# A change to a kernel

A Trainium2 kernel in raw Bass. Each change is traced through the code before it is run; then its result is given, and at the end why.

## The inputs

From the reference program:

~~~python
D_MODEL = 1024
BATCH = 1
SEQ = 512
DEPTH = 2
DEC_BATCH = 8
DEC_SEQ = 1
PAST_LEN = 2048
PAGE_SIZE = 128
N_A_LAYERS = DEPTH // 2
N_B_LAYERS = DEPTH - N_A_LAYERS
GROUP_CH = 16
N_GROUPS = D_MODEL // GROUP_CH
STATE_P = 64
DT_MIN = 0.001
DT_MAX = 0.1
N_HEADS = 16
HEAD_NOPE = 64
HEAD_ROPE = 32
HEAD_V = 64
KV_RANK = 256
Q_RANK = 384
ROPE_BASE = 10000.0
Q_BLOCK = 128
D_FF = 2816
FFN_RES = 0.5
EPS = 1e-6
NEG_BIG = -1e30
kernel_name = "yoco_s5_mla_macaron_step"
~~~

The reference program's inputs, by name, type and shape:

~~~text
x_prompt: float32 [1, 512, 1024]
x_sample: float32 [8, 1, 1024]
state_s5_re: float32 [1, 8, 64, 64]
state_s5_im: float32 [1, 8, 64, 64]
cache_ckv: float32 [160, 128, 256]
cache_kpe: float32 [160, 128, 32]
page_table: int32 [8, 16]
ffn_norm: float32 [2, 2, 1024]
ffn_w_gate: float32 [2, 2, 1024, 2816]
ffn_w_up: float32 [2, 2, 1024, 2816]
ffn_w_down: float32 [2, 2, 2816, 1024]
mix_norm: float32 [2, 1024]
s5_a_re: float32 [1, 64, 64]
s5_a_im: float32 [1, 64, 64]
s5_log_dt: float32 [1, 64]
s5_b_re: float32 [1, 64, 64, 16]
s5_b_im: float32 [1, 64, 64, 16]
s5_c_re: float32 [1, 64, 16, 64]
s5_c_im: float32 [1, 64, 16, 64]
s5_d: float32 [1, 1024]
s5_w_glu_v: float32 [1, 1024, 1024]
s5_w_glu_g: float32 [1, 1024, 1024]
mla_w_dq: float32 [1, 1024, 384]
mla_q_norm: float32 [1, 384]
mla_w_uq: float32 [1, 384, 16, 96]
mla_qn_norm: float32 [1, 64]
mla_qr_norm: float32 [1, 32]
mla_w_o: float32 [1, 1024, 1024]
kv_in_norm: float32 [1024]
kv_w_dkv: float32 [1024, 288]
kv_c_norm: float32 [256]
kv_kpe_norm: float32 [32]
kv_w_uk: float32 [256, 16, 64]
kv_w_uv: float32 [256, 16, 64]
~~~

## The kernel

This version passes the check below. Parts that the changes do not touch are left out, as marked.

~~~python
import math
from contextlib import ExitStack
import numpy as np
import concourse.bass as bass
from concourse import mybir
# ... lines 6 to 11 stand in the diff
P = 128
D = 1024
KD = D // P
SEQ = 512
NB = 8
TOK = SEQ + NB
# ... lines 18 to 21 left out
HF = NF // 2
EPS = 1e-6
NG = 64
GC = 16
NS = 64
# ... lines 27 to 30 left out
QP = 4
NPAIR = NG // 2
NH = 16
DN = 64
DR = 32
DQ = DN + DR
DV = 64
R = 256
RT = R // P
QR = 384
QT = QR // P
# ... lines 42 to 46 left out
SCALE = float(DQ) ** -0.5
HP = 32
# ... lines 49 to 54 left out
C_ID, C_MASK, C_ROT, C_BD = 0, 128, 256, 384
C_COS, C_SIN = 512, 512 + TOK
C_ST = C_SIN + TOK
C_PAR = C_ST + 64
C_IND = C_PAR + 2
C_INR = C_IND + HP + 2 * (NH // 2 - 1)
C_S32 = C_INR + HP + 4 * (NH // 4 - 1)
# ... lines 62 to 69 stand in the diff
XQ = 48
INV2PI = 1.0 / (2.0 * math.pi)
MAGIC = 12582912.0
TWO_PI = (6.28125, 0.0019350051879882812, 3.01991598e-07)
# ... lines 74 to 100 left out
class Slots:
# ... lines 102 to 104 left out
        self.at = {}
    def add(self, name, nk, dmas=1):
        self.at.setdefault(name, len(self.nk))
        self.nk.append(nk)
        self.dmas.append(dmas)
    def arrived(self, n):
        return 16 * sum(self.dmas[m] for m in range(n % 2, n + 1, 2))
def plan():
    s = Slots()
    def ffn(name):
        for _ in range(2 * NF):
            s.add(name, KD)
        for _ in range(2 * KD):
            s.add(name + "d", HF)
    ffn("ffn00")
    for _ in range(2 * KD):
        s.add("glu", KD)
    ffn("ffn01")
    s.add("kv", KD)
    s.add("kv", KD)
    s.add("kv", KD, 4)
    ffn("ffn10")
    for _ in range(QT):
# ... lines 128 to 135 stand in the diff
    return s
class Chain:
    def __init__(self, eng, sem):
        self.eng, self.sem, self.n = eng, sem, 0
    def __call__(self, ins):
        self.n = self.n + 1
        ins.then_inc(self.sem, 1)
        self.eng.wait_ge(self.sem, self.n)
def yoco_step(nc, inp, out):
    slots = plan()
    total = len(slots.nk)
    at = slots.at
    ctx = ExitStack()
    with ctx:
        def take(scope, *tensors):
            return [scope.enter_context(nc.sbuf_tensor(*t)) for t in tensors]
        def sem(name):
            return ctx.enter_context(nc.semaphore(name))
# ... lines 154 to 157 left out
        xh, xl = take(ctx, ("xh", [P, KD, TOK], F32R), ("xl", [P, KD, TOK], F32R))
        x, sq, ta, tb, cst, gain, cT, kpT, ones, epsc, sd, rstd, rstc, rbc = take(
# ... lines 160 to 163 left out
        raw = take(ctx, *[(f"raw{j}", [P, HF * P], F32) for j in range(2)])
# ... lines 165 to 190 left out
        with ExitStack() as s:
            qlat, qpe, snew = take(s, ("qlat", [P, RT, NB, HP], F32), ("qpe", [P, NB, 4, HP], F32),
                                   ("snew", [NB, NB, HP], F32))
            with ExitStack() as m:
                qq, chh, chl = take(m, ("qq", [P, NQT, TOK], F32), ("chh", [P, RT, TOK], F32R),
                                    ("chl", [P, RT, TOK], F32R))
                with ExitStack() as a:
                    cqf, cqh, cql, qsq, uk, ukT = take(
# ... lines 199 to 208 stand in the diff
                    ("cbT", [P, RT, PAST], F32), ("kbT", [P, 4, P], F32), ("mb", [P, NB], F32), ("nmb", [P, NB], F32),
                    ("lb", [P, NB], F32), ("pb", [P, KB], F32), ("pbT", [P, NQ, P], F32), ("ob", [P, NB, R], F32),
                    ("mrow", [NB, NQ, HP], F32), ("lrow", [NB, NQ, HP], F32), ("grow1", [NB, HP], F32),
                    ("nrow", [NB, HP], F32), ("trow", [NB, HP], F32), ("own_s", [NB, HP], F32), ("own_w", [NB, NB, HP], F32))
        ps = ctx.enter_context(nc.psum_tensor("ps", [P, 8, 512], F32))
        xsm = tb[:, 0, 0:2 * NPAIR * NB].rearrange("p (r n b) -> p r n b", r=2, n=NPAIR)
        nwt, wsel = (tb[:, i, 0:NB * HP].rearrange("p (b h) -> p b h", b=NB) for i in range(2))
        def prm(j, n=1):
            src, j = (cT[0:NG].rearrange("p r t -> p (r t)"), j) if j < 16 else (kpT[0:NG, :], j - 16)
# ... lines 218 to 223 left out
        ident = cst[:, C_ID:C_ID + P]
        cosT, sinT = cst[:, C_COS:C_COS + TOK], cst[:, C_SIN:C_SIN + TOK]
        w_in = [sem("w_in0"), sem("w_in1")]
        w_hi, w_lo, w_used = sem("w_hi"), sem("w_lo"), sem("w_used")
        x_in = [sem(f"x_in{j}") for j in range(5)]
        c_in, g_in, p_in, g_zero, filled = sem("c_in"), sem("g_in"), sem("p_in"), sem("g_zero"), sem("filled")
        id_in, gf_in, x_free = sem("ident_in"), sem("ffn_gain_in"), sem("x_free")
        g_tr, g_rdy, x_tr, x_upd, sq_rdy, ss_done = (sem(n) for n in ("g_tr", "g_rdy", "x_tr", "x_upd", "sq_rdy", "ss_done"))
        std_rdy, rstd_rdy, rb_rdy = sem("std_rdy"), sem("rstd_rdy"), sem("rb_rdy")
        xn_rdy, xh_rdy, xl_rdy = sem("xn_rdy"), sem("xh_rdy"), sem("xl_rdy")
        f_sig, f_g, f_u, f_t, f_h, f_hi, f_lo, g_sig = (sem(n) for n in ("f_sig", "f_g", "f_u", "f_t", "f_h", "f_hi", "f_lo", "g_sig"))
        m_zero, d_o2, t_in, s_cz, s_ue, s_uz = sem("mla_zero"), sem("dec_o_head"), sem("trig_in"), sem("s5_ct_zero"), sem("s5_u_blocks"), sem("s5_u_zero")
        s_cpi, s_lam = sem("s5_cp_im"), sem("s5_lam_done")
        dch, ach, gch = sem("dch"), sem("ach"), sem("gch")
        pa, pd, pe_p = sem("par_act"), sem("par_dve"), sem("par_pe")
        s_in, s_tr, s_u, s_z, s_be, s_mu, s_e, s_ev, s_bb, s_bp, s_wb, s_x, s_xe = (sem("s5_" + n) for n in (
            "in", "tr", "u", "zero", "be", "mu", "lam", "lam_sb", "bb", "bp", "wb", "x", "x_sb"))
        s_sn, s_cp, s_ctp, s_ct, s_kp, s_k, s_yp, s_y1, s_y2, s_y3, s_y4 = (sem("s5_" + n) for n in (
            "sample", "cp", "ct_ps", "ct", "k_ps", "k", "y_ps", "y", "y_sq", "y_arg", "y_sig"))
# ... lines 243 to 254 stand in the diff
                                      "logw", "w", "w_norm", "w_ps", "lat_ps", "fin", "of", "oh", "ol"))
        y_tr, y_sb, y_out = sem("y_tr"), sem("y_sb"), sem("y_out")
        UPD = {"load": 0, "ffn00": 8, "glu": 16, "ffn01": 24, "ffn10": 32, "wo": 40, "ffn11": 48}
        SQ = {"load": 0, "ffn00": 8, "glu": 16, "ffn01": 24, "c": 32, "kp": 34, "ffn10": 35, "dq": 43, "wo": 46}
        HID = {"ffn00": 0, "ffn01": NF, "ffn10": 2 * NF, "ffn11": 3 * NF}
        NORM = {"ffn00": 1, "s5": 2, "ffn01": 3, "kv": 4, "ckv": 5, "mla": 6, "dq": 7, "ffn11": 8}
        GEN = {"ffn00": 0, "glu": 8, "ffn01": 16, "kv": 24, "ffn10": 32, "mla": 40, "ffn11": XQ + QT}
        GAIN = {"ffn00": G_FFN[0][0], "s5": G_MIX[0], "ffn01": G_FFN[0][1], "kv": G_KV, "ffn10": G_FFN[1][0],
                "mla": G_MIX[1], "ffn11": G_FFN[1][1]}
        NEXT = {"ffn01": "kv", "ffn10": "mla"}
        XN = {"glu": 0, "dq": KD}
# ... lines 266 to 272 stand in the diff
            return ps[0:rows, b:b + 2, 0:HALF]
        def pieces(cuts, size=QTR):
            got = []
            for t in range(-(-TOK // size)):
                a, e = t * size, min(t * size + size, TOK)
                for n, (lo, hi) in enumerate(cuts):
# ... lines 279 to 281 left out
        HALVES, SPLIT = pieces([(0, HALF), (HALF, TOK)]), pieces([(0, SEQ), (SEQ, TOK)])
        def query_cols(par):
            def part(first, width, at_):
                def of_(buf, as_read=False):
                    rows = buf[par][:, 0:QT * 4 * DQ].rearrange("p (k m) -> p k m", k=QT)
                    if as_read:
# ... lines 288 to 294 stand in the diff
                         for g in range(first, past)]
                if free is not None:
                    eng.wait_ge(*free)
                for g, page in zip(range(first, past), found):
# ... lines 299 to 304 stand in the diff
            nb = NCH // NBK
            def advance(dst, src, k, w):
                both = [tmp[:, i, 0:2 * n * w].rearrange("p (r n b) -> p r n b", r=2, n=n) for i in range(2)]
                for i in range(2):
                    got = tt(both[i], mu[:, k, 2 * i:2 * i + 2, lo:hi].unsqueeze(3).to_broadcast([P, 2, n, w]),
                             src[:, i:i + 1, :, :].to_broadcast([P, 2, n, w]), ALU.mult)
# ... lines 311 to 325 left out
        def _(sp):
            sp.dma_start(xsin[:, :], inp["x_sample"][:, 0, :]).then_inc(x_in[4], 16)
# ... lines 328 to 334 left out
            def ffn(name):
                b, (l, h) = at[name], LAYER[name]
                par = b % 2
                gate = inp["ffn_w_gate"][l, h].rearrange("(k p) f -> p k f", p=P)
                up = inp["ffn_w_up"][l, h].rearrange("(k p) f -> p k f", p=P)
                down = inp["ffn_w_down"][l, h].rearrange("(k p) f -> p k f", p=P)
# ... lines 341 to 364 left out
            for r, nm_ in enumerate(("re", "im")):
                sp.dma_start(bnat[:, r, :, :], inp[f"s5_b_{nm_}"][0].rearrange("(n h) p c -> (h p) n c", h=2)).then_inc(s_in, 16)
                sp.dma_start(cz[:, r, :, :], inp[f"s5_c_{nm_}"][0].rearrange("(t g) c p -> (g c) t p", g=8)).then_inc(s_in, 16)
# ... lines 368 to 377 left out
            sp.wait_ge(w_lo, KV + 1)
            for j in range(4):
                sp.dma_start(raw[(KV + 2) % 2][:, 0:KD * P].rearrange("p (k r m) -> p k r m", k=KD, r=4)[:, :, j, :],
                             dkv[:, :, R:R + DR]).then_inc(w_in[(KV + 2) % 2], 16)
            ffn("ffn10")
            dq = inp["mla_w_dq"][0].rearrange("(k p) f -> p k f", p=P)
            for j in range(QT):
                load(DQ0 + j, (DQ0 + j) % 2, dq[:, :, j * P:j * P + P], KD)
            uq = inp["mla_w_uq"][0].rearrange("(k p) h d -> p k (h d)", p=P)
            for j in range(2):
                load(UQ0 + j, (UQ0 + j) % 2, uq[:, :, j * 4 * DQ:(j + 1) * 4 * DQ], QT, 4 * DQ)
            sp.wait_ge(w_used, DQ0)
            sp.dma_start(uk[:, :, :], inp["kv_w_uk"].rearrange("(t p) h d -> p t (h d)", p=P)).then_inc(l_in, 16)
            for j in range(2, NH // 4):
# ... lines 392 to 408 stand in the diff
            sp.wait_ge(d_pt, 16)
            pages = page_loader(sp, d_in, 0, SP_PG)
            pages(0, 0, (a_ol, NH // 2))
            pages(1, 1)
            sp.dma_start(uv[:, :, :], uvd).then_inc(d_uv, 16)
            with sp.Fori(1, NB // 2) as i:
# ... lines 415 to 420 left out
            sp.wait_ge(y_sb, KD // 2)
            sp.dma_start(out[0][0].rearrange("(t p) d -> p t d", p=P)[:, :, 0:512], yo[:, :, 0:512]).then_inc(y_out, 16)
            sp.dma_start(out[1][:, 0, 0:512], yso[:, 0:512]).then_inc(y_out, 16)
            sp.wait_ge(y_sb, KD)
            sp.dma_start(out[0][0].rearrange("(t p) d -> p t d", p=P)[:, :, 512:1024], yo[:, :, 512:1024]).then_inc(y_out, 16)
            sp.dma_start(out[1][:, 0, 512:1024], yso[:, 512:1024]).then_inc(y_out, 16)
            sp.wait_ge(y_out, 64)
            sp.wait_ge(k_out, 64)
            sp.wait_ge(s_fo, 96)
        @block.scalar
        def _(act):
# ... lines 432 to 449 left out
            def his(n, width=None):
                hi(n, n % 2, width)
# ... lines 452 to 457 left out
            def hi_loop(n0, i, step, size):
                par_ = n0 % 2
# ... lines 460 to 467 left out
            def std(tick, width, n):
# ... lines 469 to 487 left out
            def ffn(name):
# ... lines 489 to 529 left out
                def updated(d, tick, par_, upd):
# ... lines 531 to 533 left out
                    src = x[:, d, :] if isinstance(d, int) else x[:, bass.ds(d, 1), :].rearrange("p a t -> p (a t)")
# ... lines 535 to 595 left out
            def out_matrices(t):
# ... lines 597 to 599 left out
                src = ps[0:NS, 3:8, :].rearrange("p b (k q h c) -> p (b k) q h c", k=4, q=QP, h=2)
                for h in range(2):
                    rows = slice(NS * h, NS * h + NS)
# ... lines 603 to 664 left out
            for i in range(NQT):
                g, m = divmod(i, 3)
                if m == 2:
                    act.wait_ge(w_used, UQ0 + g + 1)
                else:
                    act.wait_ge(q_p, 2 * g + m + 1)
                if i >= 2:
                    act.wait_ge(q_ss, i - 1)
                tile = NH // 2 + g if m == 2 else 2 * g + m
                run(halves(qq[:, tile, :]), banks(2 * (i % 2)), ACT.Copy)
                run(halves(qsq[:, i % 2, :]), banks(2 * (i % 2)), ACT.Square).then_inc(q_ev, 1)
# ... lines 676 to 679 left out
            act.wait_ge(q_ss, NQT)
            run(sd[:, 0:QTR], ps[:, 4, 0:QTR], ACT.Sqrt, bias=epsc[:, 0:1]).then_inc(q_sd, 1)
            for i in range(NH // 2):
                act.wait_ge(l_tr, i + 1)
                run(ukT[:, i, :, :], ps[:, i % 2, 0:RT * P].rearrange("p (t m) -> p t m", t=RT), ACT.Copy).then_inc(l_ev, 1)
            act.wait_ge(l_q, 1)
            act.wait_ge(m_zero, 1)
            for h in range(2):
                for r in range(RT):
                    last = run(qlat[:, r, :, h:NH:2], ps[:, 2 + h, r * NH // 2 * NB:(r + 1) * NH // 2 * NB].rearrange("p (i b) -> p b i", b=NB), ACT.Copy)
# ... lines 690 to 739 stand in the diff
                    if q < 8:
                        run(cbT[:, q // 4, (q % 4) * 512:(q % 4) * 512 + 512], ps[:, q % 2, :], ACT.Copy).then_inc(d_ta, 1)
                    else:
                        run(kbT[:, :, :], ps[:, 0, :].rearrange("p (g k) -> p g k", g=4), ACT.Copy).then_inc(d_ta, 1)
            turned(0)
            for b in range(NB):
# ... lines 746 to 748 left out
                run(pb[:, :], ps[:, 2 + b % 2, :], ACT.Exp, bias=nmb[:, b:b + 1], scale=SCALE, accum_out=lb[:, b:b + 1]).then_inc(d_e, 1)
                act.wait_ge(d_o, b + 1)
                run(ob[:, b, :], ps[:, 5 + b % 2, 0:R], ACT.Copy).then_inc(d_oe, 1)
                if b + 1 < NB:
                    turned(b + 1)
            act.wait_ge(d_w, 1)
            run(mrow[:, :, :], mrow[:, :, :], ACT.Exp, scale=SCALE)
# ... lines 756 to 762 stand in the diff
                else:
                    high_freed("ffn11", "wo")
                    act.wait_ge(x_upd, UPD["wo"] + KD)
                    high("ffn11", d)
                square(SQ["wo"] + d, (SQ["wo"] + d) % 2, x[:, d, :], (x_upd, UPD["wo"] + d + 1))
            ffn("ffn11")
        @block.vector
        def _(dve):
            own = Chain(dve, dch)
            V = nc.vector
            tt, stt, ts, copy = V.tensor_tensor, V.scalar_tensor_tensor, V.tensor_scalar, V.tensor_copy
            def lo(n, par_, width=None):
# ... lines 775 to 778 left out
                tt(wl[par_][:, 0:size], raw[par_][:, 0:size], wh[par_][:, 0:size], ALU.subtract).then_inc(w_lo, 1)
            def los(n, width=None):
                lo(n, n % 2, width)
            def los_q(n):
# ... lines 783 to 785 left out
                last.then_inc(w_lo, 1)
            def lo_loop(n0, i, step, size):
                par_ = n0 % 2
# ... lines 789 to 936 left out
            def blocks(t):
                if t >= 2:
                    dve.wait_ge(s_x, t - 1)
                for q in range(QP):
                    rows = slice(32 * q, 32 * q + 32)
# ... lines 942 to 948 left out
            for t in range(KD):
# ... lines 950 to 955 left out
                q0, q1 = (pr[:, r, 0:2 * NS].rearrange("p (r s) -> p r s", r=2) for r in range(2))
# ... lines 957 to 1070 left out
            for k in range(RT):
                dve.wait_ge(k_ch, k + 1)
                tt(chl[:, k, :], cT[:, k, :], chh[:, k, :], ALU.subtract).then_inc(k_cl, 1)
# ... lines 1074 to 1078 left out
            dve.wait_ge(q_sd, 1)
            V.reciprocal(rstc[:, 0:QTR], sd[:, 0:QTR]).then_inc(q_rs, 1)
            def rope(n):
                tile = Q_ORDER[n]
                dve.wait_ge(q_n, n + 1)
                if n >= 1:
                    dve.wait_ge(q_rdy, n)
                tt(ta[:, 0, :], qq[:, tile, :], cosT, ALU.mult)
                dve.wait_ge(q_rot, n + 1)
                own(tt(halves(tb[:, 0, :]), halves(sinT), banks(2 * (n % 2)), ALU.mult))
                tt(qq[:, tile, :], ta[:, 0, :], tb[:, 0, :], ALU.add).then_inc(q_rdy, 1)
            for n, tile in enumerate(Q_ORDER):
                dve.wait_ge(q_rb, n + 1)
                gq = G_QR if n < NH // 4 else G_QN
                stt(halves(qq[:, tile, :]), halves(qq[:, tile, :]), gain[:, gq:gq + 1], banks(4 + 2 * (n % 2)), ALU.mult, ALU.mult).then_inc(q_n, 1)
                if 1 <= n <= NH // 4:
                    rope(n - 1)
            dve.wait_ge(m_zero, 1)
# ... lines 1097 to 1164 stand in the diff
                    copy(cbT[:, q // 4, (q % 4) * 512:(q % 4) * 512 + 512], ps[:, q % 2, :]).then_inc(d_td, 1)
            turned(0)
            for b in range(NB):
                dve.wait_ge(d_s, b + 1)
                own(V.tensor_reduce(mb[:, b:b + 1], ps[:, 2 + b % 2, :], AX.X, ALU.max))
                ts(nmb[:, b:b + 1], mb[:, b:b + 1], -SCALE, None, ALU.mult).then_inc(d_m, 1)
# ... lines 1171 to 1173 left out
                copy(pbT[:, :, :], ps[:, 4, :].rearrange("p (m q) -> p m q", m=NQ)).then_inc(d_pe, 1)
# ... lines 1175 to 1186 left out
            tt(mrow[:, :, :], mrow[:, :, :], grow1[:, :].unsqueeze(1).to_broadcast([NB, NQ, HP]), ALU.subtract).then_inc(d_w, 1)
# ... lines 1188 to 1208 left out
            dve.wait_ge(d_o2, 1)
            for h in range(2):
                last = copy(of[DV * h:DV * h + DV, :, :],
                            ps[DV * h:DV * h + DV, 0, 0:NH * NB].rearrange("p (n b h) -> p n b h", n=NH // 2, b=NB)[:, :, :, h])
# ... lines 1213 to 1219 stand in the diff
                else:
                    dve.wait_ge(x_upd, UPD["wo"] + d)
                    for k in range(KD - 1):
                        low("ffn11", k, GEN["ffn11"] + k)
                dve.wait_ge(w_used, WO0 + d + 1)
                tt(halves(x[:, d, :]), halves(x[:, d, :]), banks(2 * (d % 2)), ALU.add).then_inc(x_upd, 1)
            dve.wait_ge(x_upd, UPD["wo"] + KD)
# ... lines 1227 to 1229 left out
        def _(pe):
            mm = nc.tensor.matmul
            def product(n, par_, nk, srcs, bank, width=P, ready=None, first=True, last=True, free=False, each=None):
                h_, l_, k0 = srcs
                pe.wait_ge(w_lo, n + 1)
# ... lines 1235 to 1248 left out
            X = (xh, xl, 0)
            def turn(dst, src, rows=P):
                return nc.tensor.transpose(dst, src, ident[0:rows, 0:rows])
# ... lines 1252 to 1281 left out
            def ffn(name):
                b, F, U, S, G = at[name], HID[name], UPD[name], SQ.get(name), GEN[name]
# ... lines 1284 to 1322 left out
                def down(d, n, j, prev=None):
# ... lines 1324 to 1437 left out
            def turn_out(t):
# ... lines 1439 to 1445 left out
                for k in range(2 * L + 4):
                    j, r = divmod(k, 2)
                    if j == 0:
                        src = cz[:, r, t, :]
                    elif j <= L:
                        src = cp[:, t % 2, r, (j - 1) * NS:j * NS]
                    else:
                        src = bz[:, t, r, :]
# ... lines 1454 to 1535 left out
            def mean_squares(i):
                g, m = divmod(i, 3)
                at_ = C_INR + 4 * (NH // 4 - 1 - g) if m == 2 else C_IND + 2 * (NH // 2 - 1 - 2 * g - m)
# ... lines 1539 to 1565 left out
            for n, tile in enumerate(Q_ORDER):
                if n >= 2:
                    pe.wait_ge(q_n, n - 1)
# ... lines 1569 to 1574 left out
                got.then_inc(q_rb, 1)
                if 1 <= n <= NH // 4:
                    rotated(n - 1)
            pe.wait_ge(q_n, NQT)
            pe.wait_ge(q_rdy, NH // 4)
            for r in range(RT):
                for i in range(NH // 2):
                    c = (r * (NH // 2) + i) * NB
                    for h in range(2):
                        got = mm(ps[:, 2 + h, c:c + NB], ukT[DN * h:DN * h + DN, i, r, :], qq[DN * h:DN * h + DN, i, SEQ:TOK],
                                 start=True, stop=True, skip_group_check=True)
# ... lines 1586 to 1588 left out
            for r in range(RT):
                mm(ps[0:NB, 3, 0:NB * HP], cT[:, r, SEQ:TOK], qlat[:, r, :, :].rearrange("p b h -> p (b h)"), start=r == 0, stop=False)
            got = mm(ps[0:NB, 3, 0:NB * HP], kpT[0:DR, SEQ:TOK], qpe[0:DR, :, 0, :], start=False, stop=True)
# ... lines 1592 to 1665 stand in the diff
                pe.wait_ge(d_kin[j], (b // 2 + 1) * 2 * 16 * (NPG - SP_PG))
                for q in range(9):
                    before = (5 if q % 2 == 0 else 4) * b + q // 2
                    if before:
                        pe.wait_ge(d_td if q % 2 else d_ta, before)
                    for s in range(4):
                        if q < 8:
                            src = cb[:, j, 4 * (q % 4) + s, (q // 4) * P:(q // 4) * P + P]
                        else:
                            src = kb[:, j, 4 * s:4 * s + 4, :].rearrange("p g e -> p (g e)")
# ... lines 1676 to 1739 left out
        def _(pool):
            own = Chain(pool, gch)
            G = nc.gpsimd
# ... lines 1743 to 1746 left out
            rows = [(0, 32, inp["ffn_norm"].rearrange("l s (k p) -> (l s k) p", p=P)),
# ... lines 1748 to 1791 left out
            for r in range(2):
                for h in range(2):
                    rows = slice(NS * h, NS * h + NS)
# ... lines 1795 to 1823 left out
            T(sn[:, :, :, :], sn[:, :, :, :], xsm[:, :, :, :], ALU.add).then_inc(s_sn, 1)
            pool.wait_ge(s_sn, 2)
            G.memset(ct[:, :, :, :, :], 0.0)
            G.memset(bt[:, :, :, :], 0.0).then_inc(s_cz, 1)
# ... lines 1828 to 1840 left out
            pool.dma_start(out[7][0].rearrange("(t p) r -> p t r", p=P), cko[:, :, R:R + DR]).then_inc(k_out, 16)
            pool.dma_start(out[8][:, 0, :], cks[:, 0:R]).then_inc(k_out, 16)
            pool.dma_start(out[9][:, 0, :], cks[:, R:R + DR]).then_inc(k_out, 16)
# ... lines 1844 to 1855 stand in the diff
            with_pages(1, 1)
            with pool.Fori(1, NB // 2) as i:
                for j in range(2):
# ... lines 1859 to 1866 left out
def kernel(**inputs):
# ... lines 1868 to 1872 left out
    inp = {name: nc.dram_tensor(name, a.shape, mybir.dt.from_np(a.dtype), kind="ExternalInput").ap()
# ... lines 1874 to 1878 left out
~~~

## The check

Each version is built for the chip and then run in the instruction-level simulator with its race detector on. The run must end, and the outputs must be finite and agree with the reference within bounds. A version can fail by a data race, a semaphore race, a deadlock, NaN or inf, wrong values, a read of memory that it has not written, or a refusal by the build. The simulator fills memory that was never written with NaN and refuses most reads of bytes that still belong to an earlier tile.

## Change 1, to the kernel above

~~~diff
--- before.py
+++ after.py
@@ -6,6 +6,7 @@
 F32 = mybir.dt.float32
 F32R = mybir.dt.float32r
 I32 = mybir.dt.int32
+BF16 = mybir.dt.bfloat16
 ALU = mybir.AluOpType
 ACT = mybir.ActivationFunctionType
 AX = mybir.AxisListType
@@ -62,8 +63,9 @@
 C_E4 = C_S32 + HP
 C_COLS = C_E4 + NQ
 C_GRP, C_ALL = C_COLS, C_COLS + D
-S_AT = [(0, 0), (0, P), (1, 0), (2, 0)]
-S_STEPS = [(3,), (2,), (1, 0)]
+S_STEPS = (3, 2, 1, 0)
+T_STEPS = ((0, (0,)), (512, (1,)), (896, (2, 3)))
+Q_POS = (0, 2, 1, 3)
 NQT = 3 * NH // 4
 Q_ORDER = [NH // 2 + g for g in range(NH // 4)] + list(range(NH // 2))
 NSS = len(S_STEPS)
@@ -128,8 +130,8 @@
         s.add("dq", KD)
     for _ in range(NH // 4):
         s.add("uq", 3 * QT)
-    for _ in range(NH // 2):
-        s.add("pair", 2 * RT, 2)
+    for _ in range(NH // 4):
+        s.add("quad", 4 * RT, 2)
     for _ in range(KD):
         s.add("wo", KD)
     ffn("ffn11")
@@ -199,10 +201,10 @@
                         a, ("cqf", [P, QT, TOK], F32), ("cqh", [P, QT, TOK], F32R), ("cql", [P, QT, TOK], F32R),
                         ("qsq", [P, 2, TOK], F32), ("uk", [P, RT, NH * DN], F32), ("ukT", [P, NH // 2, RT, P], F32))
                 with ExitStack() as a:
-                    qs, kk, vv, pp, pT, mx, nm, sm, rs = take(
-                        a, ("qs", [DQ, 2, SEQ], F32), ("kk", [DQ, 4, SEQ], F32), ("vv", [P, 2, 4, P], F32),
-                        ("pp", [P, 2, 4, SEQ], F32), ("pT", [P, 2, 10 * P], F32), ("mx", [P, 4], F32),
-                        ("nm", [P, 2, 4], F32), ("sm", [P, 2, 4], F32), ("rs", [P, 2, 4], F32))
+                    kk, vv, pp, pT, maskb, identb, mx, nm, sm, rs = take(
+                        a, ("kk", [P, 2, SEQ], F32), ("vv", [P, 2, 4, 2 * P], F32), ("pp", [P, 2, 10 * P], F32),
+                        ("pT", [P, 2, 10 * P], F32), ("maskb", [P, P], BF16), ("identb", [P, P], BF16),
+                        ("mx", [P, 2, 4, 2], F32), ("nm", [P, 2, 4, 2], F32), ("sm", [P, 2, 4, 2], F32), ("rs", [P, 2, 4, 2], F32))
             with ExitStack() as m:
                 uv, cb, kb, cbT, kbT, mb, nmb, lb, pb, pbT, ob, mrow, lrow, grow1, nrow, trow, own_s, own_w = take(
                     m, ("uv", [P, RT, NH * DV], F32), ("cb", [P, 2, NPG, R], F32), ("kb", [P, 2, NPG, DR], F32),
@@ -243,12 +245,12 @@
         s_fp, s_fe, s_fo = sem("s5_fin_ps"), sem("s5_fin"), sem("s5_fin_out")
         k_ev, k_n, k_rot, k_rdy, k_ch, k_cl, k_op, k_oe, k_out = (sem("kv_" + n) for n in (
             "copied", "norm", "rot", "rdy", "hi", "lo", "out_ps", "out_sb", "out"))
-        q_c, q_p, q_ev, q_ss, q_sd, q_rs, q_rb, q_n, q_rot, q_rdy, a_qd = (sem("q_" + n) for n in (
-            "down", "tile", "copied", "ss", "std", "rstd", "rb", "norm", "rot", "rdy", "att_dve"))
+        q_c, q_p, q_ev, q_ss, q_sd, q_rs, q_rb, q_n, q_rot, q_rdy = (sem("q_" + n) for n in (
+            "down", "tile", "copied", "ss", "std", "rstd", "rb", "norm", "rot", "rdy"))
         l_in, l_tr, l_ev, l_q, l_qe, l_pe, l_s, l_rdy = (sem("lat_" + n) for n in (
             "in", "tr", "ev", "q", "q_sb", "qpe", "snew", "rdy"))
-        a_k, a_ke, a_ve, a_qs, a_s, a_m, a_e, a_p, a_t, a_te, a_to, a_o, a_oh, a_ol, a_kp = (sem("att_" + n) for n in (
-            "k", "k_sb", "v_sb", "qs", "s", "max", "exp", "p", "tr", "tr_a", "tr_d", "o", "oh", "ol", "kpe"))
+        a_k, a_ke, a_v, a_ve, a_mk, a_s, a_m, a_e, a_p, a_t, a_te, a_to, a_o, a_oh, a_ol = (sem("att_" + n) for n in (
+            "k", "k_sb", "v", "v_sb", "mask", "s", "max", "exp", "p", "tr", "tr_a", "tr_d", "o", "oh", "ol"))
         d_in, d_kin = [sem("dec_in0"), sem("dec_in1")], [sem("dec_kin0"), sem("dec_kin1")]
         d_uv, d_pt, d_t, d_ta, d_td, d_s, d_m, d_e, d_pt2, d_pe, d_o, d_oe, d_rt, d_w, d_we, d_ws, d_wp, d_l, d_fin, d_of, d_oh, d_ol = (
             sem("dec_" + n) for n in ("uv", "pt", "tr", "tr_a", "tr_d", "s", "max", "exp", "p_tr", "p_sb", "o", "o_sb", "rows",
@@ -266,7 +268,7 @@
         XF = {"glu": 0, "kv": KD - 1, "wo": 2 * (KD - 1)}
         LAYER = {"ffn00": (0, 0), "ffn01": (0, 1), "ffn10": (1, 0), "ffn11": (1, 1)}
         KV = at["kv"]
-        DQ0, UQ0, PR0, WO0 = at["dq"], at["uq"], at["pair"], at["wo"]
+        DQ0, UQ0, PR0, WO0 = at["dq"], at["uq"], at["quad"], at["wo"]
         def halves(ap):
             return ap.rearrange("p (h t) -> p h t", h=2)
         def banks(b, rows=P):
@@ -288,7 +290,14 @@
                         return rows.rearrange("p k (h d) -> p k h d", d=DQ)[:, :, :, first:first + width]
                     return rows[:, :, at_:at_ + 4 * width].rearrange("p k (h d) -> p k h d", d=width)
                 return of_
-            return part(0, DN, 0), part(DN, DR, 4 * DN)
+            def rotary(b):
+                def of_(buf, as_read=False):
+                    rows = buf[par][:, 0:QT * 4 * DQ].rearrange("p (k m) -> p k m", k=QT)
+                    if as_read:
+                        return rows.rearrange("p k (a b d) -> p k a b d", a=2, b=2)[:, :, :, b, DN:DQ]
+                    return rows[:, :, 4 * DN + 2 * b * DR:4 * DN + 2 * (b + 1) * DR].rearrange("p k (a d) -> p k a d", a=2)
+                return of_
+            return part(0, DN, 0), rotary(0), rotary(1)
         def page_loader(eng, arrived, first, past):
             def pages(b, j, free=None):
                 found = [eng.value_load(pt[0:1, bass.ds(b * NPG + g, 1)], min_val=0, max_val=NPOOL - 1)
@@ -299,6 +308,13 @@
                     eng.dma_start(cb[:, j, g, :], inp["cache_ckv"][bass.ds(page, 1)].rearrange("a p r -> p (a r)")).then_inc(arrived[j], 16)
                     eng.dma_start(kb[:, j, g, :], inp["cache_kpe"][bass.ds(page, 1)].rearrange("a p r -> p (a r)")).then_inc(arrived[j], 16)
             return pages
+        def prob(i, h, t):
+            w = P * (t + 1)
+            if i % 2:
+                at_ = (1152, 896, 512, 0)[t]
+                return pp[:, h, at_:at_ + w]
+            buf, at_ = ((sq, 256), (sq, 0), (tb, 0), (ta, 0))[t]
+            return buf[:, h, at_:at_ + w]
         def chunk_scan(own, tt, tmp, lo, hi, done=None):
             n = hi - lo
             blk = xs[:, :, lo:hi, 1:NCH + 1].rearrange("p r n (b m) -> p r n b m", m=NBK)
@@ -392,17 +408,14 @@
                 load(UQ0 + j, (UQ0 + j) % 2, uq[:, :, j * 4 * DQ:(j + 1) * 4 * DQ], QT, 4 * DQ)
             ukd = inp["kv_w_uk"].rearrange("(t p) h d -> p t (h d)", p=P)
             uvd = inp["kv_w_uv"].rearrange("(t p) h d -> p t (h d)", p=P)
-            def load_pair(i, j):
-                n, par = i * 2 + (PR0 + j), (PR0 + j) % 2
+            def load_quad(q):
+                n, par = PR0 + q, (PR0 + q) % 2
                 sp.wait_ge(w_lo, n - 1)
-                for o, src in ((0, ukd), (RT, uvd)):
-                    sp.dma_start(raw[par][:, o * P:(o + RT) * P].rearrange("p (t m) -> p t m", m=P),
-                                 src[:, :, bass.ds((i * 2 + j) * P, P)]).then_inc(w_in[par], 16)
-            load_pair(0, 0)
-            load_pair(0, 1)
-            with sp.Fori(1, NH // 4) as i:
-                for j in range(2):
-                    load_pair(i, j)
+                for o, src in ((0, ukd), (2 * RT, uvd)):
+                    sp.dma_start(raw[par][:, o * P:(o + 2 * RT) * P].rearrange("p (t m) -> p t m", t=RT),
+                                 src[:, :, 2 * q * P:2 * (q + 1) * P]).then_inc(w_in[par], 16)
+            for q in range(NH // 4):
+                load_quad(q)
             wo = inp["mla_w_o"][0].rearrange("(k p) f -> p k f", p=P)
             for j in range(2):
                 load(WO0 + j, (WO0 + j) % 2, wo[:, :, j * P:j * P + P], KD)
@@ -690,50 +703,53 @@
             last.then_inc(l_qe, 1)
             act.wait_ge(l_s, 1)
             run(snew[:, :, :], ps[0:NB, 3, 0:NB * HP].rearrange("p (b h) -> p b h", b=NB), ACT.Copy).then_inc(l_rdy, 1)
-            for j in range(4):
-                last = run(kk[DN:DQ, j, :], kpT[DN:DQ, 0:SEQ], ACT.Copy)
-            last.then_inc(a_kp, 1)
-            def keys(i, j):
+            run(identb[:, :], ident, ACT.Copy)
+            run(maskb[:, :], cst[:, C_MASK:C_MASK + P], ACT.Copy).then_inc(a_mk, 1)
+            def keys(i):
                 act.wait_ge(a_k, i + 1)
-                if not (isinstance(i, int) and i < 2):
-                    act.wait_ge(a_s, (2 * i - 2) * NSS)
+                run(kk[:, i % 2, :], ps[:, 7, :], ACT.Copy).then_inc(a_ke, 1)
+            def softmax(i, n):
+                t = S_STEPS[n]
+                act.wait_ge(a_m, i * NSS + n + 1)
+                if i >= 2:
+                    act.wait_ge(a_t, 6 * (i - 1))
                 for h in range(2):
-                    last = run(kk[0:DN, 2 * j + h, :], ps[DN * h:DN * h + DN, 7, :], ACT.Copy)
-                last.then_inc(a_ke, 1)
-            def softmax(g, j):
-                if not (isinstance(g, int) and g < 2):
-                    act.wait_ge(a_t, g - 1)
-                for n, tiles in enumerate(S_STEPS):
-                    act.wait_ge(a_m, g * NSS + n + 1)
-                    for t in tiles:
-                        b, c = S_AT[t]
-                        last = run(pp[:, j, t, 0:P * (t + 1)], ps[:, b, c:c + P * (t + 1)], ACT.Exp,
-                                   bias=nm[:, j, t:t + 1], scale=SCALE, accum_out=sm[:, j, t:t + 1])
-                    last.then_inc(a_e, 1)
-            def probs(g, j):
-                act.wait_ge(a_t, g + 1)
-                if not (isinstance(g, int) and g < 2):
-                    act.wait_ge(a_o, g - 1)
-                run(pT[:, j, 0:512], ps[:, 3, :], ACT.Copy)
-                run(pT[:, j, 1024:1280], ps[:, 5, 0:256], ACT.Copy).then_inc(a_te, 1)
+                    last = run(prob(i, h, t), ps[:, 2 * (n % 2) + h, 0:P * (t + 1)], ACT.Exp,
+                               bias=nm[:, i % 2, t, h:h + 1], scale=SCALE, accum_out=sm[:, i % 2, t, h:h + 1])
+                last.then_inc(a_e, 1)
+            def probs(i, f):
+                h, s = divmod(f, 3)
+                c, blocks_ = T_STEPS[s]
+                act.wait_ge(a_t, i * 6 + f + 1)
+                if i >= 1:
+                    act.wait_ge(a_o, i)
+                w = sum(4 - b for b in blocks_) * P
+                run(pT[:, h, c:c + w], ps[:, 4 + f % 2, 0:w], ACT.Copy).then_inc(a_te, 1)
             def weighted(i):
-                act.wait_ge(a_o, i * 2 + 2)
-                run(xh[:, bass.ds(i, 1), 0:SEQ].rearrange("p a t -> p (a t)"), ps[:, 6, :], ACT.Copy).then_inc(a_oh, 1)
-            keys(0, 0)
+                act.wait_ge(a_o, i + 1)
+                run(xh[:, i, 0:SEQ], ps[:, 6, :], ACT.Copy).then_inc(a_oh, 1)
             his(PR0 + 1)
-            softmax(0, 0)
+            keys(0)
+            keys(1)
+            for n in range(NSS):
+                softmax(0, n)
             for i in range(NH // 2):
-                for j in range(2):
-                    g = 2 * i + j
-                    probs(g, j)
-                    if j == 0 and i + 1 < NH // 2:
-                        keys(i + 1, (i + 1) % 2)
-                    if j == 1 and i + 1 < NH // 2:
-                        his(PR0 + i + 2)
-                    if g + 1 < NH:
-                        softmax(g + 1, 1 - j)
-                    if j == 1:
-                        weighted(i)
+                more = i + 1 < NH // 2
+                if i % 2 == 0 and more:
+                    his(PR0 + i // 2 + 2)
+                if more:
+                    softmax(i + 1, 0)
+                probs(i, 0)
+                if more:
+                    softmax(i + 1, 1)
+                if i + 2 < NH // 2:
+                    keys(i + 2)
+                probs(i, 2)
+                if more:
+                    softmax(i + 1, 2)
+                    softmax(i + 1, 3)
+                probs(i, 4)
+                weighted(i)
             def turned(b):
                 for q in range(0, 9, 2):
                     act.wait_ge(d_t, b * 9 + (q + 1))
@@ -756,7 +772,6 @@
             run(nrow[:, :], nrow[:, :], ACT.Exp, scale=SCALE).then_inc(d_we, 1)
             act.wait_ge(d_of, 1)
             run(xh[:, :, SEQ:TOK], of[:, :, :], ACT.Copy).then_inc(d_oh, 1)
-            his(WO0 + 1)
             for d in range(KD):
                 if d < KD - 1:
                     his(WO0 + d + 2)
@@ -1097,68 +1112,71 @@
             dve.wait_ge(q_rdy, NH // 4)
             for k in range(4):
                 for h in range(4):
-                    last = copy(qpe[DR * k:DR * k + DR, :, k, h:NH:4], qq[DR * h:DR * h + DR, NH // 2:NQT, SEQ:TOK].rearrange("p g b -> p b g"))
+                    last = copy(qpe[DR * k:DR * k + DR, :, k, Q_POS[h]:NH:4], qq[DR * h:DR * h + DR, NH // 2:NQT, SEQ:TOK].rearrange("p g b -> p b g"))
             last.then_inc(l_pe, 1)
-            def query_rows(g):
-                if g % 2:
-                    copy(qs[0:DN, g % 2, :], qq[DN:P, g // 2, 0:SEQ])
-                last = copy(qs[DN:DQ, g % 2, :], qq[DR * (g % 4):DR * (g % 4) + DR, NH // 2 + g // 4, 0:SEQ])
-                last.then_inc(a_qd, 1)
-            def values(i, j):
-                dve.wait_ge(w_used, i + (PR0 + 1))
-                if not (isinstance(i, int) and i < 2):
-                    dve.wait_ge(a_o, 2 * i - 2)
-                copy(vv[:, j, :, :], ps[:, 7, :].rearrange("p (t m) -> p t m", t=4)).then_inc(a_ve, 1)
-            def maximum(g, j):
-                if not (isinstance(g, int) and g < 1):
-                    dve.wait_ge(a_m, g * NSS)
-                for n, tiles in enumerate(S_STEPS):
-                    dve.wait_ge(a_s, g * NSS + n + 1)
-                    for t in tiles:
-                        b, c = S_AT[t]
-                        last = V.tensor_reduce(mx[:, t:t + 1], ps[:, b, c:c + P * (t + 1)], AX.X, ALU.max)
-                    own(last)
-                    lo_, hi_ = min(tiles), max(tiles) + 1
-                    ts(nm[:, j, lo_:hi_], mx[:, lo_:hi_], -SCALE, None, ALU.mult).then_inc(a_m, 1)
-            def normalise(g, j):
-                dve.wait_ge(a_e, (g + 1) * NSS)
-                if not (isinstance(g, int) and g < 2):
-                    dve.wait_ge(a_p, g - 1)
-                own(V.reciprocal(rs[:, j, :], sm[:, j, :]))
-                for t in range(4):
-                    p_ = pp[:, j, t, 0:P * (t + 1)]
-                    last = ts(p_, p_, rs[:, j, t:t + 1], None, ALU.mult)
+            def values(q, part):
+                if part:
+                    dve.wait_ge(w_used, PR0 + q + 1)
+                else:
+                    dve.wait_ge(a_v, q + 1)
+                if q >= 2:
+                    dve.wait_ge(a_o, 2 * q - 2)
+                copy(vv[:, q % 2, 2 * part:2 * part + 2, :], ps[:, 7, :].rearrange("p (t m) -> p t m", t=2)).then_inc(a_ve, 1)
+            def maximum(i, n):
+                t = S_STEPS[n]
+                step = i * NSS + n
+                dve.wait_ge(a_s, step + 1)
+                if step >= 1:
+                    dve.wait_ge(a_m, step)
+                own(V.tensor_reduce(mx[:, i % 2, t, :], ps[:, 2 * (n % 2):2 * (n % 2) + 2, 0:P * (t + 1)], AX.X, ALU.max))
+                ts(nm[:, i % 2, t, :], mx[:, i % 2, t, :], -SCALE, None, ALU.mult).then_inc(a_m, 1)
+            def normalise(i, n):
+                t = S_STEPS[n]
+                dve.wait_ge(a_e, i * NSS + n + 1)
+                own(V.reciprocal(rs[:, i % 2, t, :], sm[:, i % 2, t, :]))
+                for h in range(2):
+                    p_ = prob(i, h, t)
+                    last = ts(p_, p_, rs[:, i % 2, t, h:h + 1], None, ALU.mult)
                 last.then_inc(a_p, 1)
-            def probs(g, j):
-                dve.wait_ge(a_t, g + 1)
-                if not (isinstance(g, int) and g < 2):
-                    dve.wait_ge(a_o, g - 1)
-                copy(pT[:, j, 512:1024], ps[:, 4, :]).then_inc(a_to, 1)
-            dve.wait_ge(l_s, 1)
-            dve.wait_ge(q_n, NQT)
-            query_rows(0)
-            query_rows(1)
+            def probs(i, f):
+                h, s = divmod(f, 3)
+                c, blocks_ = T_STEPS[s]
+                dve.wait_ge(a_t, i * 6 + f + 1)
+                if i >= 1:
+                    dve.wait_ge(a_o, i)
+                w = sum(4 - b for b in blocks_) * P
+                copy(pT[:, h, c:c + w], ps[:, 4 + f % 2, 0:w]).then_inc(a_to, 1)
+            los(PR0 + 1)
             values(0, 0)
-            los(PR0 + 1)
+            values(0, 1)
             maximum(0, 0)
-            query_rows(2)
-            normalise(0, 0)
+            for n in range(1, NSS):
+                maximum(0, n)
+                normalise(0, n - 1)
+            normalise(0, NSS - 1)
             for i in range(NH // 2):
-                for j in range(2):
-                    g = 2 * i + j
-                    if g + 1 < NH:
-                        maximum(g + 1, 1 - j)
-                    if g + 3 < NH:
-                        query_rows(g + 3)
-                    probs(g, j)
-                    if j == 1 and i + 1 < NH // 2:
-                        los(PR0 + i + 2)
-                        values(i + 1, (i + 1) % 2)
-                    if g + 1 < NH:
-                        normalise(g + 1, 1 - j)
-                    if j == 1:
-                        dve.wait_ge(a_oh, i + 1)
-                        tt(xl[:, i, 0:SEQ], ps[:, 6, :], xh[:, i, 0:SEQ], ALU.subtract).then_inc(a_ol, 1)
+                more = i + 1 < NH // 2
+                if more:
+                    maximum(i + 1, 0)
+                probs(i, 1)
+                if i % 2 == 0 and more:
+                    los(PR0 + i // 2 + 2)
+                if more:
+                    maximum(i + 1, 1)
+                    normalise(i + 1, 0)
+                    maximum(i + 1, 2)
+                probs(i, 3)
+                if more:
+                    normalise(i + 1, 1)
+                    maximum(i + 1, 3)
+                    normalise(i + 1, 2)
+                if i + 2 < NH // 2:
+                    values(i // 2 + 1, i % 2)
+                if more:
+                    normalise(i + 1, 3)
+                probs(i, 5)
+                dve.wait_ge(a_oh, i + 1)
+                tt(xl[:, i, 0:SEQ], ps[:, 6, :], xh[:, i, 0:SEQ], ALU.subtract).then_inc(a_ol, 1)
             def turned(b):
                 for q in range(1, 9, 2):
                     dve.wait_ge(d_t, b * 9 + (q + 1))
@@ -1213,7 +1231,6 @@
             last.then_inc(d_of, 1)
             dve.wait_ge(d_oh, 1)
             tt(xl[:, :, SEQ:TOK], of[:, :, :], xh[:, :, SEQ:TOK], ALU.subtract).then_inc(d_ol, 1)
-            los(WO0 + 1)
             for d in range(KD):
                 if d < KD - 1:
                     los(WO0 + d + 2)
@@ -1592,74 +1609,110 @@
             got.then_inc(l_s, 1)
             terms = ((wh, chh), (wh, chl), (wl, chh))
             def keys(i):
-                par_ = (PR0 + i) % 2
-                pe.wait_ge(w_lo, PR0 + i + 1)
+                q, par_ = i // 2, (PR0 + i // 2) % 2
+                pe.wait_ge(w_lo, PR0 + q + 1)
                 if i >= 1:
-                    pe.wait_ge(a_ve, i)
+                    pe.wait_ge(a_ke, i)
                 else:
                     pe.wait_ge(k_cl, RT)
+                if i >= 2:
+                    pe.wait_ge(a_ve, i)
                 for r in range(RT):
                     for m, (w, c) in enumerate(terms):
-                        got = mm(ps[:, 7, :], w[par_][:, r * P:r * P + P], c[:, r, 0:SEQ], start=r == 0 and m == 0, stop=r == RT - 1 and m == 2)
+                        at_ = 2 * r * P + (i % 2) * P
+                        got = mm(ps[:, 7, :], w[par_][:, at_:at_ + P], c[:, r, 0:SEQ], start=r == 0 and m == 0, stop=r == RT - 1 and m == 2)
                 got.then_inc(a_k, 1)
-            def values(i):
-                par_ = (PR0 + i) % 2
-                pe.wait_ge(a_ke, i + 1)
-                for t in range(4):
+            def values(q, part):
+                par_ = (PR0 + q) % 2
+                pe.wait_ge(a_ke, 2 * q + 1 + (part if q else 1))
+                if q == 0 and part == 1:
+                    pe.wait_ge(a_ve, 1)
+                for t in range(2):
+                    rows = slice((2 * part + t) * P, (2 * part + t + 1) * P)
                     for r in range(RT):
                         for m, (w, c) in enumerate(terms):
-                            got = mm(ps[:, 7, t * P:t * P + P], c[:, r, t * P:t * P + P], w[par_][:, (RT + r) * P:(RT + r) * P + P],
+                            at_ = (RT + r) * 2 * P
+                            got = mm(ps[:, 7, t * 2 * P:(t + 1) * 2 * P], c[:, r, rows], w[par_][:, at_:at_ + 2 * P],
                                      start=r == 0 and m == 0, stop=r == RT - 1 and m == 2, skip_group_check=True)
-                got.then_inc(w_used, 1)
-            def scores(g):
-                i, j = divmod(g, 2)
-                pe.wait_ge(a_qs, g // 2 + 1)
-                pe.wait_ge(a_qd, g + 1)
-                pe.wait_ge(a_ke, i + 1)
-                if g == 0:
-                    pe.wait_ge(a_kp, 1)
+                    if part == 1 and t == 1:
+                        got.then_inc(w_used, 1)
+                    elif t == 1:
+                        got.then_inc(a_v, 1)
+            def scores(i, n):
+                t = S_STEPS[n]
+                step, b = i * NSS + n, 2 * (n % 2)
+                if n == 0:
+                    pe.wait_ge(a_ke, i + 1)
+                if step == 0:
+                    pe.wait_ge(a_mk, 1)
                     pe.wait_ge(l_rdy, 1)
-                for n, tiles in enumerate(S_STEPS):
-                    if g >= 1:
-                        pe.wait_ge(a_e, (g - 1) * NSS + n + 1)
-                    for t in tiles:
-                        b, c = S_AT[t]
-                        mm(ps[:, b, c:c + P * (t + 1)], qs[:, j, t * P:t * P + P], kk[:, 2 * (i % 2) + j, 0:P * (t + 1)],
-                           start=True, stop=False, skip_group_check=True)
-                        got = mm(ps[:, b, c + P * t:c + P * (t + 1)], ident, cst[:, C_MASK:C_MASK + P], start=False, stop=True, skip_group_check=True)
-                    got.then_inc(a_s, 1)
-            T_AT = ((0, 0, 3, 0), (1, 1, 4, 0), (3, 3, 4, 384), (2, 2, 5, 0))
-            def turned_probs(g):
-                pe.wait_ge(a_p, g + 1)
-                if g >= 1:
-                    pe.wait_ge(a_te, g)
-                    pe.wait_ge(a_to, g)
-                for kb_, q0, b, c in T_AT:
-                    for q in range(q0, 4):
-                        got = turn(ps[:, b, c + (q - q0) * P:c + (q - q0 + 1) * P], pp[:, g % 2, q, kb_ * P:kb_ * P + P])
+                if step >= 2:
+                    pe.wait_ge(a_e, step - 1)
+                for h in range(2):
+                    rows = slice(DN * h, DN * h + DN)
+                    mm(ps[:, b + h, 0:P * (t + 1)], qq[rows, i, t * P:t * P + P], kk[rows, i % 2, 0:P * (t + 1)],
+                       start=True, stop=False, skip_group_check=True)
+                for h in range(2):
+                    r0 = DN * h + DR * (i % 2)
+                    mm(ps[:, b + h, 0:P * (t + 1)], qq[r0:r0 + DR, NH // 2 + i // 2, t * P:t * P + P], kpT[r0:r0 + DR, 0:P * (t + 1)],
+                       start=False, stop=False, skip_group_check=True)
+                for h in range(2):
+                    got = mm(ps[:, b + h, P * t:P * (t + 1)], identb[:, :], maskb[:, :], start=False, stop=True, skip_group_check=True)
+                got.then_inc(a_s, 1)
+            def turned_probs(i, f):
+                h, s = divmod(f, 3)
+                if f == 0:
+                    pe.wait_ge(a_p, (i + 1) * NSS)
+                before = i * 6 + f - 2
+                if before >= 0:
+                    pe.wait_ge(a_to if f % 2 else a_te, before // 2 + 1)
+                c = 0
+                for kb_ in T_STEPS[s][1]:
+                    for q in range(kb_, 4):
+                        got = turn(ps[:, 4 + f % 2, c:c + P], prob(i, h, q)[:, kb_ * P:kb_ * P + P])
+                        c = c + P
                 got.then_inc(a_t, 1)
-            def weighted(g):
-                i, j = divmod(g, 2)
-                pe.wait_ge(a_te, g + 1)
-                pe.wait_ge(a_to, g + 1)
-                pe.wait_ge(a_ve, i + 1)
-                if j == 0 and i >= 1:
+            def weighted(i):
+                pe.wait_ge(a_te, 3 * (i + 1))
+                pe.wait_ge(a_to, 3 * (i + 1))
+                pe.wait_ge(a_ve, 2 * (i // 2) + 2)
+                if i >= 1:
                     pe.wait_ge(a_ol, i)
-                for n, (kb_, q0, b, c) in enumerate(T_AT):
-                    got = mm(ps[DV * j:DV * j + DV, 6, q0 * P:SEQ], vv[:, i % 2, kb_, DV * j:DV * j + DV],
-                             pT[:, g % 2, (b - 3) * 512 + c:(b - 3) * 512 + c + (4 - q0) * P], start=n == 0, stop=n == 3, skip_group_check=True)
+                c = 0
+                for kb_ in range(4):
+                    for h in range(2):
+                        at_ = (i % 2) * P + DV * h
+                        got = mm(ps[DV * h:DV * h + DV, 6, kb_ * P:SEQ], vv[:, (i // 2) % 2, kb_, at_:at_ + DV],
+                                 pT[:, h, c:c + (4 - kb_) * P], start=kb_ == 0, stop=kb_ == 3, skip_group_check=True)
+                    c = c + (4 - kb_) * P
                 got.then_inc(a_o, 1)
             keys(0)
-            values(0)
-            scores(0)
-            for g in range(NH):
-                i, j = divmod(g, 2)
-                if g + 1 < NH:
-                    scores(g + 1)
-                turned_probs(g)
-                if i + 1 < NH // 2:
-                    values(i + 1) if j else keys(i + 1)
-                weighted(g)
+            keys(1)
+            values(0, 0)
+            values(0, 1)
+            for n in range(NSS):
+                scores(0, n)
+            for i in range(NH // 2):
+                more = i + 1 < NH // 2
+                if more:
+                    scores(i + 1, 0)
+                turned_probs(i, 0)
+                if more:
+                    scores(i + 1, 1)
+                turned_probs(i, 1)
+                if i + 2 < NH // 2:
+                    keys(i + 2)
+                if more:
+                    scores(i + 1, 2)
+                turned_probs(i, 2)
+                if more:
+                    scores(i + 1, 3)
+                turned_probs(i, 3)
+                if i + 2 < NH // 2:
+                    values(i // 2 + 1, i % 2)
+                turned_probs(i, 4)
+                turned_probs(i, 5)
+                weighted(i)
             def turned(b):
                 j = b % 2
                 pe.wait_ge(d_in[j], (b // 2 + 1) * 2 * 16 * SP_PG)
@@ -1844,12 +1897,6 @@
             pool.wait_ge(x_upd, UPD["ffn10"] + KD)
             G.memset(qlat[:, :, :, :], 0.0)
             G.memset(qpe[:, :, :, :], 0.0).then_inc(m_zero, 1)
-            pool.wait_ge(q_n, NQT)
-            pool.wait_ge(l_s, 1)
-            for g in range(0, NH, 2):
-                if g >= 2:
-                    pool.wait_ge(a_s, (g - 1) * NSS)
-                G.tensor_copy(qs[0:DN, 0, :], qq[0:DN, g // 2, 0:SEQ]).then_inc(a_qs, 1)
             pool.wait_ge(d_pt, 16)
             with_pages = page_loader(pool, d_kin, SP_PG, NPG)
             with_pages(0, 0, (a_ol, NH // 2))
~~~

### Trace

1. Hunks in order.
- BF16 name added. S_AT dropped, S_STEPS becomes (3,2,1,0), so NSS=4; T_STEPS and Q_POS are new.
- Slots: eight "pair" (nk 4) become four "quad" (nk 8, two DMAs). PR0 = at["quad"], WO0 = PR0+4.
- SBUF: qs gone; kk [P,2,512], vv [P,2,4,256], pp [P,2,1280], pT, maskb and identb in bf16; mx, nm, sm, rs per head.
- Semaphores: a_qd, a_qs, a_kp gone; a_v, a_mk new.
- query_cols gives two rotary parts; prob() places even pairs in sq, tb, ta and odd pairs in pp.
- SP: load_quad. ACT, DVE and PE: attention rewritten per pair of heads, with scores in banks 0-3, transposes in 4-5, output in 6, projections in 7. Pool: qs copies gone. his/los(WO0+1) before the wo loop are gone.

2. Rotary order. `rearrange("p k (a b d) -> p k a b d", a=2, b=2)[:, :, :, b, DN:DQ]` takes heads 2a+b and stores them at position 2b+a. Positions 0,1,2,3 hold heads 0,2,1,3, which is Q_POS. The decode copy writes `Q_POS[h]:NH:4` from rows DR*h, so it matches. In scores, pair i head h has a=i%2, b=h, and row 64h+32a equals `DN * h + DR * (i % 2)`. Read and write shapes are both [P,3,2,32].

3. Does another consumer know the order of rotary heads? `mean_squares` uses the window `C_INR + 4 * (NH // 4 - 1 - g)` for the rotary tile, and q_rb broadcasts rstd back. The constant table and the broadcast lines are left out and untouched. If the rotary part has its own statistic per head, swapping positions is harmless, since sum and broadcast swap together. If it shares a column with the nope part of head 4g+p, heads 1 and 2 of each group would mix their squares and give wrong values. The printed lines do not decide this. It stays open as a risk.

4. Weights layout. load_quad writes raw columns 0:512 as two rows of 256 for uk and 512:1024 for uv. keys reads `2 * r * P + (i % 2) * P`; values reads `(RT + r) * 2 * P` = 512, 768. Both match. The raw buffer holds HF*P columns; 2*HF = NF chunks, with D_FF/128 = 22, so 11*128 = 1408 columns, enough. Slot n waits `w_lo, n - 1`, which is lo of n-2 done.

5. Slot sequencing. ACT: PR0+1 first, then i=0,2,4,6 give PR0+2..PR0+5 = WO0+1. So the removed his(WO0+1) is covered, and los likewise; the wo loop continues at WO0+2. Slot PR0+5 reuses the buffers of PR0+3, whose w_used comes from values(3,1) at PE i=5, before i=6. PR0+2 needs values(0,1), before the loop; PR0+3 needs values(1,1) at i=1; PR0+4 needs values(2,1) at i=3. keys(2), keys(4), keys(6) need w_lo PR0+2, +3, +4, given by DVE before the loop, at i=0 and at i=2. No cycle there.

6. Bank 7 order: keys0, keys1, values(0,0), values(0,1), keys2, values(1,0), keys3, values(1,1). Waits: keys1 a_ke 1; values(0,0) a_ke 2; values(0,1) a_ve 1; keys2 a_ve 2; values(1,0) a_ke 3; keys3 a_ve 3; values(1,1) a_ke 4. In the middle, keys4 waits a_ve 4. Last, values(3,1) waits a_ke 8. Each write follows the previous reader.

7. kk reuse. ACT keys(i+2) waits only a_k = i+3. PE issues that product after all of scores(i), and the tensor engine page of the Trainium skill states that matmuls complete in program order, so the increment covers those reads. For vv, q=2 waits a_o 2 and q=3 waits a_o 4; weighted(1) and weighted(3) supply these at i=1 and i=3, before values(2,0) and values(3,0) are copied at i=2 and i=4.

8. Score banks. Step s waits `a_e, step - 1`: s=2 waits 1, s=4 waits 3, s=31 waits 30, always the exp of step s-2. ACT reads after a_m, which follows `own(V.tensor_reduce...)`, so the two readers do not share a bank at once. Steps 0 and 1 follow l_rdy, q_rdy and the uses of ukT.

9. Row tiles. Nope matmuls use rows 0:64 into bank b and 64:128 into b+1; rotary ones rows 0/32 into b and 64/96 into b+1. Could two row tiles write one bank together? The PSUM page of the Trainium skill names that as a collision. Here each rotary matmul uses rows inside its own bank's nope matmul, and the concurrent partner writes another bank. The mask matmul takes all 128 rows. Operands start at equal partitions on both sides. Flags: start over the full width, then two accumulating writes; h lives in separate banks. This place is sound.

10. bf16 mask: identb and maskb are written by ACT after l_s and released by a_mk; PE waits it at step 0. Identity is exact, and the large negative mask needs no precision. Both operands are bf16, output is fp32 PSUM.

11. prob buffers. Even: sq 256:384, sq 0:256, tb 0:384, ta 0:512; odd: 1152, 896, 512, 0 with widths 128, 256, 384, 512, ending at 1280, disjoint. Old readers of ta and tb on DVE, rope among them, finish before a_m; sq is free during attention. The declarations of sq, ta, tb are left out; two middle slots of TOK are used for tb in printed lines, and a second slot of sq or ta cannot be confirmed. Reuse: softmax(i) waits a_t 6(i-1), so softmax(2) waits 6, the last transpose of pair 0.

12. Removed a_p wait before rs is rewritten: normalise(i,n) waits a_e, ACT waited a_t 6(i-1), and PE turned only after a_p 4(i-1). The old reads of rs are ordered through that chain. nm is ordered through a_e; mx through `a_m, step`.

13. Transposes: index k waits copy k-2; k=2 waits a_te 1, k=3 waits a_to 1, k=6 waits a_te 3, k=47 waits a_to 23. Widths 512, 384, 384 land at 0, 512, 896, and weighted reads 0, 512, 896, 1152. pT is single buffered; copies of pair i wait a_o i. Bank 6 waits a_ol i; the two heads start in separate quadrants. vv columns `(i % 2) * P + DV * h` match the head.

14. Deadlock walk, i=0. PE: scores(1,0), turn 0, scores(1,1), turn 1, keys2, scores(1,2) needing a_e 5. ACT gives a_e 5 after DVE maximum(1,0), which precedes everything else in DVE's trip. scores(1,3) needs a_e 6; DVE maximum(1,1) follows probs(0,1) and los(PR0+2), both ready. ACT softmax(1,3) needs a_m 8, after DVE probs(0,3) needing turn 3, issued after scores(1,3). values(1,0) needs a_ke 3, already given. normalise(1,3) needs a_e 8, issued before ACT probs(0,4). probs(0,5), weighted, a_oh and a_ol follow. i=7 has only transposes, copies and weighted. No cycle.

15. Aliasing and space. New attention tensors total 4+8+10+10 KiB plus small ones, below the former 42 KiB. First writes follow l_s directly or through PE. Decode pages still wait a_ol 8, the last event of attention.

16. Weighing. Every printed handshake closes. The riskiest new access is the direct read of kpT and qq rows in scores, closed by `pe.wait_ge(q_rdy, NH // 4)` and the row match in step 2. The remaining doubt is the unseen indicator for rotary squares, which would show as wrong values. The forecast is a pass.

Verdict before the run: it passes the check (chance of passing: 73 in 100).

### Result

The version passed the check.

## Why change 1 passed

A near version deadlocked:

~~~text
DeadlockException: Deadlock detected!
simulate(): machine quiescent with 56 timeline(s) still parked — deadlock:
  core 0 I-11336: parked on SemWait { wait: SyncWait { sync_type: semaphore, id: 213, ant_name: Some("att_exp"), wait_mode: sem_ge_imm, wait_value: Some(1), wait_reg: None }, receive_overhead_ns: 29 }
  core 0 I-16054: parked on SemWait { wait: SyncWait { sync_type: semaphore, id: 220, ant_name: Some("att_ol"), wait_mode: sem_ge_imm, wait_value: Some(8), wait_reg: None }, receive_overhead_ns: 8 }
[cut]
~~~

From that version to this one:

~~~diff
--- before.py
+++ after.py
@@ -773,5 +773,4 @@
             act.wait_ge(d_of, 1)
             run(xh[:, :, SEQ:TOK], of[:, :, :], ACT.Copy).then_inc(d_oh, 1)
-            his(WO0 + 1)
             for d in range(KD):
                 if d < KD - 1:
@@ -1117,7 +1116,10 @@
             last.then_inc(l_pe, 1)
             def values(q, part):
-                dve.wait_ge(a_v, 2 * q + part + 1)
+                if part:
+                    dve.wait_ge(w_used, PR0 + q + 1)
+                else:
+                    dve.wait_ge(a_v, q + 1)
                 if q >= 2:
-                    dve.wait_ge(a_o, 4 * (q // 2) - 2 if q % 2 == 0 else 4 * (q // 2))
+                    dve.wait_ge(a_o, 2 * q - 2)
                 copy(vv[:, q % 2, 2 * part:2 * part + 2, :], ps[:, 7, :].rearrange("p (t m) -> p t m", t=2)).then_inc(a_ve, 1)
             def maximum(i, n):
@@ -1230,5 +1232,4 @@
             dve.wait_ge(d_oh, 1)
             tt(xl[:, :, SEQ:TOK], of[:, :, :], xh[:, :, SEQ:TOK], ALU.subtract).then_inc(d_ol, 1)
-            los(WO0 + 1)
             for d in range(KD):
                 if d < KD - 1:
~~~

The easiest place to break was the DVE prologue. PE's `values` ends part 0 with `got.then_inc(a_v, 1)` but part 1 with `got.then_inc(w_used, 1)`, so `a_v` rises once per quad. The passing version matches this with `dve.wait_ge(w_used, PR0 + q + 1)` for part 1 and `dve.wait_ge(a_v, q + 1)` for part 0.

The near version waited `2 * q + part + 1` on `a_v` for both parts. For `values(0, 1)` that is 2. PE had given 1, and its next `a_v` increment, in `values(1, 0)`, comes after the scores. DVE therefore never reached `maximum(0, 0)`, `a_m` stayed 0 and ACT could not start `softmax(0, 0)`. PE issued scores steps 0 and 1, and at step 2 `pe.wait_ge(a_e, step - 1)` asks for 1. That fits I-11336, parked on `att_exp` at 1. I-16054, on `att_ol` at 8, is likely a decode page loader waiting downstream.

The rule comes from the code: a wait must count the increments that its semaphore really receives.

The changed `a_o` expression gives 2 and 4 for q = 2 and 3 both before and after. The near version's extra `his(WO0 + 1)` and `los(WO0 + 1)` repeated a slot already split at i = 6. Their effect was not run.

On a chip. No chip run of this version is shown, and a pass in the simulator leaves that open.

The trace in hindsight. The forecast was right. Recounting confirms 2 and 4 for `a_o`, 30 for the last scores wait, 23 for the last transpose wait, and 32 KiB of large attention buffers against 42 KiB.

Step 5 closes the removed split calls. Steps 6 and 14 carry the pass, but neither matches DVE's `a_v` and `w_used` waits with PE's increments. Step 14 starts its walk at i=0, after the prologue in which the near version died, so "Every printed handshake closes" in step 16 claims more than was traced.

The result settles, for the simulator, step 3's doubt about the rotary squares and step 11's about the declarations of `ta`, `tb` and `sq`; both rested on left-out lines.

To carry over. When a projection is split into parts whose last matmuls increment different semaphores, count the increments each semaphore receives per part and match every consumer's wait to them, starting with the prologue.
